# A change to a kernel

A Trainium2 kernel in raw Bass. Each change is traced through the code before it is run; then its result is given, and at the end why.

## The inputs

From the reference program:

~~~python
D_MODEL = 1024
BATCH = 1
SEQ = 256
DEPTH = 2
D_MIX = D_MODEL
D_ATTN = D_MIX // 2
D_CONV = D_MIX - D_ATTN
N_HEADS = 4
QK_NOPE = 128
QK_ROPE = 64
V_HEAD = D_ATTN // N_HEADS
Q_LORA = 256
KV_LORA = 128
CONV_WIDTH = 3
D_IN = Q_LORA + KV_LORA + QK_ROPE + 3 * D_CONV
ROPE_BASE = 10000.0
Q_BLOCK = 128
D_FF = 2816
N_EXPERTS = 8
TOP_K = 2
D_FF_EXPERT = 3584
N_DENSE = (DEPTH + 1) // 2
N_MOE = DEPTH // 2
RMS_EPS = 1e-6
LN_EPS = 1e-5
DEEPNORM_ALPHA = (2 * DEPTH) ** 0.25
DEEPNORM_BETA = (8 * DEPTH) ** -0.25
ADA_INIT_SCALE = 0.1
kernel_name = "hybrid_mla_shortconv_moe_deepnorm_adaln"
_drawn_inputs = setup_inputs
def setup_inputs(seed: int = 0) -> dict:
    key = jax.random.key(seed)
    ks = iter(jax.random.split(key, 32))
    nrm = lambda shape, std: jax.random.normal(next(ks), shape, jnp.float32) * std
    gain = lambda shape: 1.0 + nrm(shape, 0.01)
    L = DEPTH
    x = nrm((BATCH, SEQ, D_MODEL), 1.0)
    c = nrm((BATCH, D_MODEL), 1.0)
    positions = (jnp.arange(SEQ, dtype=jnp.int32)[None, :]
                 + jax.random.randint(next(ks), (BATCH, 1), 0, 1024, dtype=jnp.int32))
    b_ada = nrm((L, 6, D_MODEL), 0.01)
    b_ada = b_ada.at[:, 2].add(1.0).at[:, 5].add(1.0).reshape(L, 6 * D_MODEL)
    return {
        "x": x,
        "c": c,
        "positions": positions,
        "w_in": nrm((L, D_MODEL, D_IN), D_MODEL ** -0.5),
        "q_norm_g": gain((L, Q_LORA)),
        "kv_norm_g": gain((L, KV_LORA)),
        "w_uq": nrm((L, Q_LORA, N_HEADS * (QK_NOPE + QK_ROPE)), Q_LORA ** -0.5),
        "w_ukv": nrm((L, KV_LORA, N_HEADS * (QK_NOPE + V_HEAD)), KV_LORA ** -0.5),
        "conv_w": nrm((L, CONV_WIDTH, D_CONV), CONV_WIDTH ** -0.5),
        "mix_norm_g": gain((L, D_MIX)),
        "w_o": nrm((L, D_MIX, D_MODEL), D_MIX ** -0.5 * DEEPNORM_BETA),
        "w_ada": nrm((L, D_MODEL, 6 * D_MODEL), D_MODEL ** -0.5 * ADA_INIT_SCALE),
        "b_ada": b_ada,
        "ln1_g": gain((L, D_MODEL)),
        "ln1_b": nrm((L, D_MODEL), 0.01),
        "ln2_g": gain((L, D_MODEL)),
        "ln2_b": nrm((L, D_MODEL), 0.01),
        "ffn_w_gate": nrm((N_DENSE, D_MODEL, D_FF), D_MODEL ** -0.5),
        "ffn_w_up": nrm((N_DENSE, D_MODEL, D_FF), D_MODEL ** -0.5),
        "ffn_w_down": nrm((N_DENSE, D_FF, D_MODEL), D_FF ** -0.5 * DEEPNORM_BETA),
        "moe_router_w": nrm((N_MOE, D_MODEL, N_EXPERTS), D_MODEL ** -0.5),
        "moe_router_b": nrm((N_MOE, N_EXPERTS), 0.01),
        "moe_w_gate": nrm((N_MOE, N_EXPERTS, D_MODEL, D_FF_EXPERT), D_MODEL ** -0.5),
        "moe_w_up": nrm((N_MOE, N_EXPERTS, D_MODEL, D_FF_EXPERT), D_MODEL ** -0.5),
        "moe_w_down": nrm((N_MOE, N_EXPERTS, D_FF_EXPERT, D_MODEL), D_FF_EXPERT ** -0.5 * DEEPNORM_BETA),
    }
def setup_inputs(seed=0):
    import zlib
    import numpy as np
    out = dict(_drawn_inputs(seed))
    spreads = {}
    factors = {'q_norm_g': 6.894,
     'kv_norm_g': 8.0,
     'mix_norm_g': 8.0,
     'ln1_g': 2.713,
     'ln2_g': 3.415,
     'moe_router_b': 31.567,
     'ln2_b': 2.863}
    for name, (base, spread) in spreads.items():
        noise = np.random.default_rng([zlib.crc32(name.encode()), seed]).standard_normal(out[name].shape)
        drawn = base * np.exp(spread * noise) if base else spread * noise
        out[name] = __import__('jax').numpy.asarray(drawn.astype(out[name].dtype))
    for name, factor in factors.items():
        out[name] = (out[name] * factor).astype(out[name].dtype)
    return out
~~~

## The kernel

This version passes the check below. Parts that the changes do not touch are left out, as marked.

~~~python
from contextlib import ExitStack
import numpy as np
import concourse.bass as bass
from concourse import mybir
F32 = mybir.dt.float32
F32R = mybir.dt.float32r
I32 = mybir.dt.int32
ALU = mybir.AluOpType
ACT = mybir.ActivationFunctionType
AX_X = mybir.AxisListType.X
P = 128
D = 1024
KC = D // P
T = 256
TT = T // P
L = 2
HEADS, NOPE, ROPE, VH = 4, 128, 64, 128
HALF = ROPE // 2
# ... lines 19 to 21 left out
CC = D_CONV // P
FF = 2816
FF_STEPS = FF // 256
E = 8
FE = 3584
E_STEPS = FE // 512
# ... lines 28 to 30 left out
ALPHA = float((2 * L) ** 0.25)
# ... lines 32 to 37 left out
UNIT = 1024
SRING = 4
HEAD = 4
SCATTER_BANKS = ((5, 6), (7, 2))
GATE_BANKS = (0, 7)
FF_UNITS = 6 * FF_STEPS
E_UNITS = 12 * E_STEPS
# ... lines 45 to 64 left out
        scale = 2.0 ** (bits - 1 - np.floor(np.log2(abs(rest))))
        part = float(np.floor(rest * scale) / scale)
# ... lines 67 to 70 left out
def ff_first_unit(s):
    return 0 if s == 0 else 4 + 6 * (s - 1)
def moe_first_unit(j):
    return 0 if j == 0 else 8 + 12 * (j - 1)
def trunk(nc, a, out):
    with ExitStack() as ctx:
        def sb(name, shape, dt=F32, stack=ctx):
            return stack.enter_context(nc.sbuf_tensor(name, shape, dt))
        sems = {}
        def sem(name):
            sems[name] = ctx.enter_context(nc.semaphore(name))
            return sems[name]
        ps = ctx.enter_context(nc.psum_tensor("ps", [P, 8, 512], F32))
# ... lines 84 to 87 left out
        x_sb = sb("x_sb", [P, TT, D])
        yv = sb("yv", [P, TT, D])
        h_t = sb("h_t", [P, KC, T])
        ln_g = sb("ln_g", [P, D])
        ln_b = sb("ln_b", [P, D])
        gate1 = sb("gate1", [P, D])
        gate2 = sb("gate2", [P, D])
# ... lines 95 to 100 stand in the diff
        before = sb("before", [P, P])
        slot_no = sb("slot_no", [P, P])
# ... lines 103 to 114 left out
        eps = sb("eps", [P, 3])
        stats = sb("stats", [P, TT, 2, 6])
        meanvar = sb("meanvar", [P, TT, 2])
        std = sb("std", [P, TT])
        rstd = sb("rstd", [P, TT])
# ... lines 120 to 123 left out
        grr = sb("grr", [P, 2, TT])
# ... lines 125 to 158 left out
        v_sb = sb("v_sb", [P, TT, HEADS * VH], stack=mix)
        gb_t = sb("gb_t", [P, CC, T], stack=mix)
        gc_t = sb("gc_t", [P, CC, T], stack=mix)
        cu = sb("cu", [P, CC, T + 2], stack=mix)
# ... lines 163 to 165 left out
        rp_q = cv[:, :, :].rearrange("p k (t h r) -> p k t h r", t=TT, h=HEADS)
        p0 = zn[:, :, :].rearrange("p t n -> p (t n)")[:, 0:HEADS * P].rearrange("p (h s) -> p h s", h=HEADS)
# ... lines 168 to 174 stand in the diff
        h_lo = sb("h_lo", [P, KC, T], F32R, ff)
        sil = sb("sil", [P, 512], stack=ff)
        hid_hi = sb("hid_hi", [P, 512], F32R, ff)
        hid_lo = sb("hid_lo", [P, 512], F32R, ff)
        hid = h_t[:, 4:8, P:T]
# ... lines 180 to 191 left out
        unit_hi, unit_lo, unit_used = sem("unit_hi"), sem("unit_lo"), sem("unit_used")
        prm_loaded, x_loaded, ln_loaded, rt_loaded = (sem("prm_loaded"), sem("x_loaded"), sem("ln_loaded"),
# ... lines 194 to 198 left out
        xn_ready, fold_ready = sem("xn_ready"), sem("fold_ready")
        x_ready, xt_mm, ht_ready = sem("x_ready"), sem("xt_mm"), sem("ht_ready")
        ht2_ready, h_hi_ready, h_lo_ready = sem("ht2_ready"), sem("h_hi_ready"), sem("h_lo_ready")
# ... lines 202 to 215 left out
        attn_mm, attn_sq, attn_scaled, ya_mm = sem("attn_mm"), sem("attn_sq"), sem("attn_scaled"), sem("ya_mm")
        var_ready, std_ready = sem("var_ready"), sem("std_ready")
# ... lines 218 to 222 left out
        sel_ready, selt_mm, selt_ready = sem("sel_ready"), sem("selt_mm"), sem("selt_ready")
        xg_mm, xg_ready, xg_hi_ready, xg_lo_ready = (sem("xg_mm"), sem("xg_ready"), sem("xg_hi_ready"),
# ... lines 225 to 230 stand in the diff
        def strip_src(l, n):
            vec, kh = n // 2, n % 2
            return a["w_ada"][l][kh * 512:(kh + 1) * 512, vec * D:(vec + 1) * D].rearrange("(c p) n -> p c n", p=P)
        def win_src(l, lo, hi):
            return a["w_in"][l][:, lo:hi].rearrange("(c p) n -> p c n", p=P)
# ... lines 236 to 246 left out
        for l in range(L):
# ... lines 248 to 259 left out
                load_ada(l, n)
# ... lines 261 to 267 stand in the diff
                        cols = slice(s * 256, (s + 1) * 256)
                        loads.append((("gu", s), [
                            (0, 2048, KC, a["ffn_w_gate"][0][:, cols].rearrange("(c p) n -> p c n", p=P)),
                            (2048, 4096, KC, a["ffn_w_up"][0][:, cols].rearrange("(c p) n -> p c n", p=P))],
                            (unit_used, ff_first_unit(s) + 4)))
# ... lines 273 to 289 left out
        def low_of(name):
            return low[place_of[name]][:, :]
# ... lines 292 to 300 left out
        for j in range(E_STEPS + 1):
            if j < E_STEPS:
# ... lines 303 to 308 stand in the diff
            base = PRM_AT[name] + l * dict(SMALL)[name] + k
# ... lines 310 to 312 left out
        def _(sp):
            sp.dma_start(c_col[:, :], a["c"].rearrange("a (k p) -> p (a k)", p=P),
                         allow_slow_non_contiguous=True).then_inc(c_loaded, 16)
            for n, (name, parts, _) in enumerate(loads):
# ... lines 317 to 319 left out
                for lo, hi, chunks, src in parts:
                    dst = raw[n % RING][:, lo:hi].rearrange("p (c n) -> p c n", c=chunks)
                    sp.dma_start(dst, src).then_inc(half_full[n] if n < EARLY and lo == 0 else slot_full[n % RING], 16)
                if name == ("ada", 0, 1):
                    for t in range(TT):
                        sp.dma_start(x_sb[:, t, :], a["x"][0, t * P:(t + 1) * P, :]).then_inc(x_loaded, 16)
# ... lines 326 to 381 left out
        def _(act):
            count = [0]
            def link(ins):
                count[0] += 1
                ins.then_inc(act_order, 1)
                act.wait_ge(act_order, count[0])
            def ada_init(k):
                if k >= 2:
                    act.wait_ge(bank7_full, bank7(("ada", (k - 2) // VECS, (k - 2) % VECS,
                                                   1 if (k - 2) % VECS in GATES else 0)) + 1)
                act.activation(ada_acc[:, k % 2, :], ada_bias[:, :], ACT.Copy, scale=ident[:, k:k + 1]).then_inc(ada_set, 1)
            def drain_ada(l, vec, part=0):
                use = bank7(("ada", l, vec, part))
                act.wait_ge(bank7_full, use + 1)
                if vec in GATES:
                    act.activation((gate1 if vec == 2 else gate2)[:, part * 512:(part + 1) * 512], ps[:, 7, :],
                                   ACT.Copy).then_inc(bank7_free, 1)
                else:
                    row = {0: 0, 1: 1, 3: 2, 4: 3}[vec]
                    one = vec in (1, 4)
                    act.activation(modc[:, l, row, :], ps[:, 7, 0:KC], ACT.Identity,
                                   bias=ones[:, 0:1] if one else eps[:, 2:3]).then_inc(bank7_free, 1)
# ... lines 404 to 428 stand in the diff
                for dst, src in ((ln_g, a[f"ln{k % 2 + 1}_g"]), (ln_b, a[f"ln{k % 2 + 1}_b"])):
                    act.dma_start(dst[:, :], src[k // 2:k // 2 + 1, :].to_broadcast([P, D])).then_inc(ln_loaded, 16)
            act.wait_ge(bias_zero, 1)
            act.dma_start(ada_bias[0:L * VECS, :], a["b_ada"].rearrange("l (v n) -> (l v) n", n=D)).then_inc(bias_loaded, 16)
# ... lines 433 to 447 left out
            act.wait_ge(bank7_full, bank7("params") + 1)
# ... lines 449 to 455 stand in the diff
                for t in range(TT):
                    act.wait_ge(za_mm, TT * l + t + 1)
                    act.activation(v_sb[:, t, 0:Q_LORA], ps[:, 4 + t, 0:Q_LORA], ACT.Square,
                                   accum_out=ssq[:, 0, t:t + 1])
                    act.activation(v_sb[:, t, Q_LORA:Q_LORA + KV_LORA], ps[:, 4 + t, Q_LORA:Q_LORA + KV_LORA], ACT.Square,
# ... lines 461 to 463 left out
                act.activation(rms[:, 1, :], ssq[:, 1, :], ACT.Sqrt, scale=1.0 / KV_LORA, bias=eps[:, 0:1]).then_inc(rms_ready, 1)
                act.wait_ge(zb_mm, l + 1)
                act.activation(gb_t[:, :, :].rearrange("p c t -> p (c t)"), ps[:, 0:2, :].rearrange("p b n -> p (b n)"),
                               ACT.Copy).then_inc(gb_ready, 1)
                ln_rows(2 * l)
                act.wait_ge(zc_mm, l + 1)
                act.activation(gc_t[:, :, :].rearrange("p c t -> p (c t)"), ps[:, 2:4, :].rearrange("p b n -> p (b n)"),
                               ACT.Copy).then_inc(gc_ready, 1)
# ... lines 472 to 502 left out
                for t in range(TT):
                    act.wait_ge(yc_mm, TT * l + t + 1)
                    for half, bank in enumerate(((0, 1), (3, 6))[t]):
                        e = act.activation(yv[:, t, half * 512:(half + 1) * 512], ps[:, bank, :], ACT.Copy,
                                           scale=grr[:, 0, t:t + 1])
# ... lines 508 to 513 left out
                act.activation(p_t0[:, :, 0:P], ps[:, 0, :].rearrange("p (h q) -> p h q", h=HEADS), ACT.Copy).then_inc(pt_ready, 1)
                act.wait_ge(pt_mm, 3 * l + 3)
                act.activation(p_t1[:, :, :], ps[:, 3, :].rearrange("p (h q) -> p h q", h=HEADS), ACT.Copy).then_inc(pt_ready, 1)
# ... lines 517 to 520 left out
                act.activation(sq[:, 2:4, :], ps[:, 4, :].rearrange("p (h q) -> p h q", h=2), ACT.Square).then_inc(attn_sq, 1)
# ... lines 522 to 528 stand in the diff
                if s >= 1:
                    act.wait_ge(hid_done, s)
                act.activation(sil[:, :], ps[:, 0, :], ACT.Silu).then_inc(silu_done, 1)
            def ff_hid(s):
                act.wait_ge(hid_done, s + 1)
                if s >= 1:
                    act.wait_ge(unit_used, ff_first_unit(s + 1))
                act.activation(hid_hi[:, :].rearrange("p (f n) -> p f n", f=4), hid, ACT.Copy).then_inc(hid_hi_ready, 1)
            def ff_unit(name, lo, u):
                if lo == 0:
                    wait_load(act, name)
                if u >= SRING:
                    act.wait_ge(unit_used, u - SRING + 1)
                act.activation(w_hi[:, u % SRING, :], slot_of(name)[:, lo:lo + UNIT], ACT.Copy).then_inc(unit_hi, 1)
            def drain_ff_ada(i):
                l, n = FF_ADA[i][1:]
# ... lines 545 to 557 stand in the diff
                        drain_ff_ada(s - 1)
                    u += 4
                if s >= 1:
                    for k in range(2):
                        ff_unit(("dn", s - 1), k * UNIT, u + k)
                if s == FF_STEPS:
                    ff_hid(s - 1)
                    drain_ff_ada(s - 1)
                if s < FF_STEPS:
# ... lines 567 to 575 stand in the diff
                    act.wait_ge(slot_full[moe_slot(m)], moe_full(i, m))
                act.wait_ge(unit_used, i * E_UNITS + (FF_UNITS + k - SRING + 1))
                act.activation(w_hi[:, (FF_UNITS + k) % SRING, :],
# ... lines 579 to 584 stand in the diff
                act.wait_ge(xg_mm, i + 1)
                for c in range(KC // 2):
                    e = act.activation(xg[:, c, :], ps[:, 5, c * P:(c + 1) * P], ACT.Identity,
                                       scale=modf[:, 3, 1, c:c + 1], bias=modf[:, 3, 0, c:c + 1])
                e.then_inc(xg_ready, 1)
                act.wait_ge(xg_ready, i + 1)
                act.activation(xg_hi[:, 0:KC // 2, :], xg[:, 0:KC // 2, :], ACT.Copy).then_inc(xg_hi_ready, 1)
            gathered(0)
            def item(i, head, tail):
# ... lines 594 to 617 left out
                act.wait_ge(unit_used, i * E_UNITS + (FF_UNITS + E_UNITS))
                for half in range(2):
                    act.activation(y_hi[half], ps[:, 3 + half, :].rearrange("p (f n) -> p f n", f=4), ACT.Copy).then_inc(y_ready, 1)
# ... lines 621 to 628 left out
            def overflow(r):
                with act.If(n_items > E + r):
                    item(E + r, False, False)
# ... lines 632 to 638 stand in the diff
            def link(ins):
                count[0] += 1
                ins.then_inc(dve_order, 1)
                dve.wait_ge(dve_order, count[0])
            def ada_part(l, n, first, last):
# ... lines 644 to 646 left out
                for c in range(first, last):
# ... lines 648 to 660 left out
                    ins = dve.scalar_tensor_tensor(acc, w[:, c, :], c_act[:, 4 * kh + c:4 * kh + c + 1], acc, ALU.mult, ALU.add)
                    if c < (2 if k < EARLY else 3):
                        link(ins)
                    else:
# ... lines 665 to 690 stand in the diff
                scale = modc[:, l, row + 1, :]
                dve.tensor_tensor(modf[:, v, 1, :], prm_col((v - 1) // 2, name + "_g", 0, KC), scale, ALU.mult)
# ... lines 693 to 715 stand in the diff
            for n in range(4):
                ada(0, n)
            def residual(k, t):
                dst = x_res[:, t, :] if k == 2 else x_sb[:, t, :]
                dve.wait_ge(xn_ready, TT * k + t + 1)
                dve.wait_ge(ln_loaded, 32 * (k + 1))
                if k == 2:
                    link(dve.scalar_tensor_tensor(dst, yv[:, t, :], ALPHA, ln_g[:, :], ALU.mult, ALU.mult))
                    dve.scalar_tensor_tensor(dst, ln_b[:, :], ALPHA, dst, ALU.mult, ALU.add).then_inc(x_ready, 1)
                else:
                    link(dve.tensor_tensor(dst, yv[:, t, :], ln_g[:, :], ALU.mult))
                    dve.tensor_tensor(dst, dst, ln_b[:, :], ALU.add).then_inc(x_ready, 1)
            def angle_table():
# ... lines 729 to 731 left out
                for t in range(TT):
                    for k in range(2):
                        ins = dve.tensor_scalar(ang[:, k, t, :], freq[:, :], pos_f[:, t:t + 1], None, ALU.mult)
# ... lines 735 to 744 left out
            def rotate(dst1, dst2, x1, x2, cos, sin, tmp):
                dve.tensor_tensor(tmp[0], x1, cos, ALU.mult)
                dve.tensor_tensor(tmp[1], x2, sin, ALU.mult)
                dve.tensor_tensor(tmp[2], x2, cos, ALU.mult)
# ... lines 749 to 757 stand in the diff
                for t in range(TT):
# ... lines 759 to 823 left out
                for t in range(TT):
# ... lines 825 to 827 left out
                    for h in range(HEADS):
                        ins = dve.tensor_scalar(p[:, h, :], p[:, h, :], rden[:, t, h:h + 1], None, ALU.mult)
                    ins.then_inc(prob_ready, 1)
# ... lines 831 to 834 left out
                for h in range(HEADS):
                    ins = dve.tensor_scalar(a_t[:, h, :], ps[:, 2 + 2 * (h // 2), (h % 2) * T:(h % 2 + 1) * T],
                                            prm_col(l, "mix_norm_g", h), None, ALU.mult)
                ins.then_inc(attn_scaled, 1)
# ... lines 839 to 841 left out
                dve.wait_ge(bank7_free, bank7(("ada", l, 2, 1)) + 1)
                for t in range(TT):
                    link(dve.tensor_tensor(yv[:, t, :], yv[:, t, :], gate1[:, :], ALU.mult))
# ... lines 845 to 861 stand in the diff
                                  w_hi[:, u % SRING, :].bitcast(F32), ALU.subtract).then_inc(unit_lo, 1)
# ... lines 863 to 866 left out
            def hidden_lo(n, value):
                dve.wait_ge(hid_hi_ready, n + 1)
# ... lines 869 to 881 stand in the diff
                        ada_part(*FF_ADA[s][1:], k, k + 1)
                    u += 4
                if s >= 1:
                    for k in range(2):
                        ff_unit(("dn", s - 1), k * UNIT, u + k)
                if s in (2, 3):
                    residual(0, s - 2)
                if s < FF_STEPS:
                    if s >= 1:
                        dve.wait_ge(hid_lo_ready, s)
# ... lines 892 to 908 stand in the diff
                dve.wait_ge(unit_hi, i * E_UNITS + (FF_UNITS + k + 1))
# ... lines 910 to 922 stand in the diff
                ins = dve.max(top[:, t, :], logit[:, t, :])
            link(ins)
            for t in range(TT):
                dve.tensor_scalar(expo[:, t, :], logit[:, t, :], top[:, t, 0:1], None, ALU.subtract).then_inc(rel_ready, 1) \
                    if t == TT - 1 else dve.tensor_scalar(expo[:, t, :], logit[:, t, :], top[:, t, 0:1], None, ALU.subtract)
                dve.tensor_scalar(above[:, t, :], logit[:, t, :], top[:, t, 1:2], None, ALU.is_gt)
                ins = dve.tensor_scalar(pads[:, 0, t, E:], logit[:, t, :], top[:, t, 1:2], None, ALU.is_equal)
# ... lines 930 to 937 left out
            for t in range(TT):
                ins = dve.scalar_tensor_tensor(chosen[:, t, :], pads[:, 1, t, E:], n_above[:, t:t + 1],
# ... lines 940 to 1088 left out
        def _(pe):
# ... lines 1090 to 1118 left out
                m.then_inc(bank7_full, 1)
            def warm(n, bank, l):
# ... lines 1121 to 1158 stand in the diff
                def channels(name, bank):
                    wait_load(pe, name)
# ... lines 1161 to 1262 left out
                for h in range(HEADS):
                    bank, o = 2 + 2 * (h // 2), (h % 2) * T
# ... lines 1265 to 1276 left out
                oa = slot_of(("oa", l)).rearrange("p (c n) -> p c n", c=4)
# ... lines 1278 to 1328 stand in the diff
                    ff_rows(s, 0, 0)
# ... lines 1330 to 1332 left out
                    ff_rows(s, 1, 1)
                else:
                    ff_ada(s - 1, 0)
# ... lines 1336 to 1353 stand in the diff
            pe.matmul(ps[:, 4, 64 + E:64 + 2 * E], ones[:, :], chosen[:, 0, :], start=False, stop=True)
# ... lines 1355 to 1366 left out
            def item(i, head, tail):
# ... lines 1368 to 1372 left out
                def rows(j, what, bank):
                    for k in range(4):
                        hi, lo = unit(moe_first_unit(j) + 4 * what + k)
# ... lines 1376 to 1462 left out
~~~

## The check

Each version is built for the chip and then run in the instruction-level simulator with its race detector on. The run must end, and the outputs must be finite and agree with the reference within bounds. A version can fail by a data race, a semaphore race, a deadlock, NaN or inf, wrong values, a read of memory that it has not written, or a refusal by the build. The simulator fills memory that was never written with NaN and refuses most reads of bytes that still belong to an earlier tile.

## Change 1, to the kernel above

~~~diff
--- before.py
+++ after.py
@@ -95,6 +95,7 @@
         ada_acc = sb("ada_acc", [P, 2, D])
         ada_bias = sb("ada_bias", [P, D])
         c_col = sb("c_col", [P, KC])
+        att_tmp = sb("att_tmp", [P, D])
         ident = sb("ident", [P, P])
         ones = sb("ones", [P, P])
         causal = sb("causal", [P, P])
@@ -168,7 +169,6 @@
         p1, cv_t, a_t = gb_t, gc_t, cv
         p_t0, p_t1 = qn_t, kn_t[:, :, 0:P]
         sq = h_t[:, 0:CC, :]
-        att_tmp = (v_sb[:, :, :].rearrange("p t n -> p (t n)"), gb_t[:, :, :].rearrange("p c t -> p (c t)"))
         ff = ExitStack()
         w_hi = sb("w_hi", [P, SRING, UNIT], F32R, ff)
         h_hi = sb("h_hi", [P, KC, T], F32R, ff)
@@ -225,6 +225,7 @@
                                                      sem("xg_lo_ready"))
         y_ready, y_lo_ready, scatter_mm, acc_ready = (sem("y_ready"), sem("y_lo_ready"), sem("scatter_mm"),
                                                       sem("acc_ready"))
+        ff_mm = sem("ff_mm")
         res_added, z_ready = sem("res_added"), sem("z_ready")
         xg2_ready, xg2_hi = sem("xg2_ready"), sem("xg2_hi")
         out_done = sem("out_done")
@@ -261,7 +262,7 @@
             load_pe(("oc", l), [(0, SLOT, 4, a["w_o"][l][512:1024, :].rearrange("(c p) n -> p c n", p=P))],
                     (yc_mm, TT * (l + 1)))
             load_pe(("oa", l), [(0, SLOT, 4, a["w_o"][l][0:512, :].rearrange("(c p) n -> p c n", p=P))],
-                    (ya_mm, TT * (l + 1)))
+                    (ya_mm, 2 * TT * (l + 1)))
             if l == 0:
                 for s in range(FF_STEPS + 1):
                     if s < FF_STEPS:
@@ -303,6 +304,16 @@
                 e_loads += [("g", j), ("u", j)]
             if j >= 1:
                 e_loads.append(("d", j - 1))
+        HT, HT2 = (0, 8, 20, 32), (0, 8, 12, 16)
+        ACT_C, DVE_C = (0, 1, 2, 3), (4, 5, 6, 7)
+        def chunk_ready(v, t, c):
+            if v >= 1 and t == 0:
+                return ht_ready, HT[v] + c + 1
+            if c in ACT_C:
+                return ht_ready, HT[v] + (8 if v else 4 * t) + ACT_C.index(c) + 1
+            return ht2_ready, HT2[v] + (0 if v else 4 * t) + DVE_C.index(c) + 1
+        def side(h, b):
+            return h[:, 4 * b:4 * b + 4, P:T]
         def bank7(use):
             return BANK7.index(use)
         def prm_col(l, name, k=0, n=1):
@@ -404,25 +415,27 @@
                 k = l * VECS + vec
                 if part == (1 if vec in GATES else 0) and k + 2 < L * VECS:
                     ada_init(k + 2)
-            def modulate(v, l, row, last):
+            def modulate(v, l, row, last, t):
                 if v == 0:
                     act.wait_ge(bank7_free, bank7(last) + 1)
                     shift, scale = modc[:, l, row, :], modc[:, l, row + 1, :]
                 else:
                     act.wait_ge(fold_ready, v)
                     shift, scale = modf[:, v, 0, :], modf[:, v, 1, :]
-                for n, c0 in enumerate((0, 4)):
-                    act.wait_ge(xt_mm, KC * v + c0 + 2)
-                    for c in (c0, c0 + 1):
-                        act.activation(h_t[:, c, :], ps[:, c // 2, (c % 2) * T:(c % 2) * T + T], ACT.Identity,
-                                       scale=scale[:, c:c + 1], bias=shift[:, c:c + 1]).then_inc(ht_ready, 1)
-                    if v == 1:
-                        act.wait_ge(ht_ready, KC // 2 * v + 2 * n + 2)
-                        act.activation(h_hi[:, c0:c0 + 2, :], h_t[:, c0:c0 + 2, :], ACT.Copy).then_inc(h_hi_ready, 1)
-            def layer_std(k):
-                for t in range(TT):
-                    act.wait_ge(var_ready, TT * k + t + 1)
-                    act.activation(std[:, t:t + 1], meanvar[:, t, 1:2], ACT.Sqrt, bias=eps[:, 1:2]).then_inc(std_ready, 1)
+                tok = slice(t * P, (t + 1) * P)
+                for c in range(KC) if v >= 1 and t == 0 else ACT_C:
+                    act.wait_ge(xt_mm, TT * KC * v + KC * t + (c | 3) + 1)
+                    act.activation(h_t[:, c, tok], ps[:, 2 * t + c // 4, (c % 4) * P:(c % 4 + 1) * P], ACT.Identity,
+                                   scale=scale[:, c:c + 1], bias=shift[:, c:c + 1]).then_inc(ht_ready, 1)
+                if v == 1:
+                    act.wait_ge(ht_ready, HT[v] + (8 if t == 0 else 12))
+                    if t == 0:
+                        act.activation(h_hi[:, :, tok], h_t[:, :, tok], ACT.Copy).then_inc(h_hi_ready, 1)
+                    else:
+                        act.activation(side(h_hi, 0), side(h_t, 0), ACT.Copy).then_inc(h_hi_ready, 1)
+            def layer_std(k, t):
+                act.wait_ge(var_ready, TT * k + t + 1)
+                act.activation(std[:, t:t + 1], meanvar[:, t, 1:2], ACT.Sqrt, bias=eps[:, 1:2]).then_inc(std_ready, 1)
             def ln_rows(k):
                 if k >= 1:
                     act.wait_ge(x_ready, TT * k)
@@ -449,7 +462,14 @@
             act.activation(prm[:, :], ps[:, 7, 0:PRM], ACT.Copy).then_inc(bank7_free, 1)
             drain_ada(0, 1)
             def mixer(l):
-                modulate(2 * l, l, 0, ("ada", l, 1, 0))
+                if l == 0:
+                    modulate(0, 0, 0, ("ada", 0, 1, 0), 0)
+                    modulate(0, 0, 0, ("ada", 0, 1, 0), 1)
+                else:
+                    layer_std(1, 0)
+                    modulate(2, 1, 0, None, 0)
+                    layer_std(1, 1)
+                    modulate(2, 1, 0, None, 1)
                 if l == 0:
                     act.wait_ge(angles, 1)
                     act.activation(trig[:, :, :, :], ang[:, :, :, :], ACT.Sin).then_inc(trig_ready, 1)
@@ -522,7 +542,6 @@
                 act.wait_ge(bank7_full, bank7(("ssq_attn", l)) + 1)
                 act.activation(gstd[:, 1, :], ps[:, 7, 0:TT], ACT.Sqrt, scale=1.0 / 512,
                                bias=eps[:, 0:1]).then_inc(bank7_free, 1)
-                layer_std(2 * l)
             mixer(0)
             def ff_silu(s):
                 act.wait_ge(unit_used, ff_first_unit(s) + 4)
@@ -545,13 +564,18 @@
                 if n % 2:
                     for part in range(2 if n // 2 in GATES else 1):
                         drain_ada(l, n // 2, part)
-            ff_unit(("gu", 0), 0, 0)
-            modulate(1, 0, 2, None)
+            for k in range(4):
+                ff_unit(("gu", 0), k * UNIT, k)
+            layer_std(0, 0)
+            modulate(1, 0, 2, None, 0)
+            layer_std(0, 1)
+            modulate(1, 0, 2, None, 1)
             for s in range(FF_STEPS + 1):
                 u = ff_first_unit(s)
                 if s < FF_STEPS:
-                    for k in range(1 if s == 0 else 0, 4):
-                        ff_unit(("gu", s), k * UNIT, u + k)
+                    for k in range(4):
+                        if s >= 1:
+                            ff_unit(("gu", s), k * UNIT, u + k)
                         if s >= 1 and k == 2:
                             ff_hid(s - 1)
                     if s >= 1:
@@ -567,9 +591,7 @@
                     ff_silu(s)
                 if s == 4:
                     ln_rows(1)
-            layer_std(1)
             mixer(1)
-            modulate(3, 1, 2, None)
             def moe_hi(i, k):
                 m = k // 4
                 if k % 4 == 0:
@@ -579,6 +601,10 @@
                                raw[moe_slot(m)][:, (k % 4) * UNIT:(k % 4 + 1) * UNIT], ACT.Copy).then_inc(unit_hi, 1)
             for k in range(HEAD):
                 moe_hi(0, k)
+            layer_std(2, 0)
+            modulate(3, 1, 2, None, 0)
+            layer_std(2, 1)
+            modulate(3, 1, 2, None, 1)
             act.wait_ge(rel_ready, 1)
             act.activation(expo[:, :, :], expo[:, :, :], ACT.Exp).then_inc(expo_ready, 1)
             def gathered(i):
@@ -632,7 +658,8 @@
                     if r + 1 < OVER:
                         overflow(r + 1)
             overflow(0)
-            layer_std(3)
+            layer_std(3, 0)
+            layer_std(3, 1)
         @block.vector
         def _(dve):
             count = [0]
@@ -665,26 +692,29 @@
                         ins.then_inc(ada_summed, 1)
             def ada(l, n):
                 ada_part(l, n, 0, 4)
-            def modulate(v, l, row, last):
+            def modulate(v, l, row, last, t):
                 if v == 0:
                     dve.wait_ge(bank7_free, bank7(last) + 1)
                     shift, scale = modc[:, l, row, :], modc[:, l, row + 1, :]
                 else:
                     shift, scale = modf[:, v, 0, :], modf[:, v, 1, :]
-                for n, c0 in enumerate((2, 6)):
-                    dve.wait_ge(xt_mm, KC * v + c0 + 2)
-                    for c in (c0, c0 + 1):
-                        dve.tensor_scalar(h_t[:, c, :], ps[:, c // 2, (c % 2) * T:(c % 2) * T + T],
-                                          scale[:, c:c + 1], shift[:, c:c + 1], ALU.mult,
-                                          ALU.add).then_inc(ht2_ready, 1)
-                    if v == 1:
-                        dve.wait_ge(ht2_ready, KC // 2 * v + 2 * n + 2)
-                        link(dve.tensor_copy(h_hi[:, c0:c0 + 2, :], h_t[:, c0:c0 + 2, :]))
-                        for c1 in (c0, c0 - 2):
-                            if c1 == c0 - 2:
-                                dve.wait_ge(h_hi_ready, n + 1)
-                            dve.tensor_tensor(h_lo[:, c1:c1 + 2, :], h_t[:, c1:c1 + 2, :],
-                                              h_hi[:, c1:c1 + 2, :].bitcast(F32), ALU.subtract).then_inc(h_lo_ready, 1)
+                tok = slice(t * P, (t + 1) * P)
+                for c in DVE_C:
+                    dve.wait_ge(xt_mm, TT * KC * v + KC * t + (c | 3) + 1)
+                    dve.tensor_scalar(h_t[:, c, tok], ps[:, 2 * t + c // 4, (c % 4) * P:(c % 4 + 1) * P],
+                                      scale[:, c:c + 1], shift[:, c:c + 1], ALU.mult, ALU.add).then_inc(ht2_ready, 1)
+                if v == 1:
+                    dve.wait_ge(ht2_ready, HT2[v] + 4)
+                    link(dve.tensor_copy(side(h_hi, 1), side(h_t, 1)))
+                    for b in (1, 0):
+                        if b == 0:
+                            dve.wait_ge(h_hi_ready, 2)
+                        dve.tensor_tensor(side(h_lo, b), side(h_t, b), side(h_hi, b).bitcast(F32),
+                                          ALU.subtract).then_inc(h_lo_ready, 1)
+            def first_lo():
+                dve.wait_ge(h_hi_ready, 1)
+                dve.tensor_tensor(h_lo[:, :, 0:P], h_t[:, :, 0:P], h_hi[:, :, 0:P].bitcast(F32),
+                                  ALU.subtract).then_inc(h_lo_ready, 1)
             def fold(v):
                 l, row, name = v // 2, 2 * (v % 2), ("ln1", "ln2")[(v - 1) % 2]
                 dve.wait_ge(bank7_free, bank7(("ada", l, (1, 4)[v % 2], 0)) + 1)
@@ -693,23 +723,19 @@
                 link(dve.tensor_tensor(modf[:, v, 0, :], prm_col((v - 1) // 2, name + "_b", 0, KC), scale, ALU.mult))
                 dve.tensor_tensor(modf[:, v, 0, :], modf[:, v, 0, :], modc[:, l, row, :], ALU.add).then_inc(fold_ready, 1)
                 dve.wait_ge(fold_ready, v)
-            def layer_norm(k, gated):
-                for t in range(TT):
-                    y = yv[:, t, :]
-                    gated(t)
-                    if k == 1:
-                        link(dve.scalar_tensor_tensor(y, x_sb[:, t, :], ALPHA, y, ALU.mult, ALU.add))
-                    for half in range(2):
-                        ins = dve.bn_stats(stats[:, t, half, :], yv[:, t, half * 512:(half + 1) * 512])
-                    link(ins)
-                    dve.bn_aggr(meanvar[:, t, :], stats[:, t, :, :]).then_inc(var_ready, 1)
-                for t in range(TT):
-                    y = yv[:, t, :]
-                    dve.wait_ge(var_ready, TT * k + t + 1)
-                    dve.wait_ge(std_ready, TT * k + t + 1)
-                    link(dve.reciprocal(rstd[:, t:t + 1], std[:, t:t + 1]))
-                    ins = dve.tensor_scalar(y, y, meanvar[:, t, 0:1], rstd[:, t:t + 1], ALU.subtract, ALU.mult)
-                    ins.then_inc(xn_ready, 1)
+            def layer_norm(k, t, gated):
+                for half in range(2):
+                    cols = slice(half * 512, (half + 1) * 512)
+                    gated(t, half, cols)
+                    ins = dve.bn_stats(stats[:, t, half, :], yv[:, t, cols])
+                link(ins)
+                dve.bn_aggr(meanvar[:, t, :], stats[:, t, :, :]).then_inc(var_ready, 1)
+            def normalise(k, t):
+                y = yv[:, t, :]
+                dve.wait_ge(var_ready, TT * k + t + 1)
+                dve.wait_ge(std_ready, TT * k + t + 1)
+                link(dve.reciprocal(rstd[:, t:t + 1], std[:, t:t + 1]))
+                dve.tensor_scalar(y, y, meanvar[:, t, 0:1], rstd[:, t:t + 1], ALU.subtract, ALU.mult).then_inc(xn_ready, 1)
             dve.memset(cu[:, :, 0:2], 0.0)
             dve.wait_ge(consts, 1)
             dve.wait_ge(c_ready, 1)
@@ -749,9 +775,10 @@
                 link(dve.tensor_tensor(tmp[3], x1, sin, ALU.mult))
                 dve.tensor_tensor(dst1, tmp[0], tmp[1], ALU.subtract)
                 return dve.tensor_tensor(dst2, tmp[2], tmp[3], ALU.add)
-            def mixer(l):
-                modulate(2 * l, l, 0, ("ada", l, 1, 0))
+            def mixer(l, between, behind):
                 if l == 0:
+                    modulate(0, 0, 0, ("ada", 0, 1, 0), 0)
+                    modulate(0, 0, 0, ("ada", 0, 1, 0), 1)
                     angle_table()
                 dve.wait_ge(rms_ready, l + 1)
                 link(dve.reciprocal(rrms[:, :, :], rms[:, :, :]))
@@ -845,17 +872,23 @@
                     link(dve.scalar_tensor_tensor(yv[:, t, :], x_sb[:, t, :], ALPHA, yv[:, t, :], ALU.mult, ALU.add))
                 dve.wait_ge(bank7_free, bank7(("ssq_attn", l)) + 1)
                 link(dve.reciprocal(grr[:, 1, :], gstd[:, 1, :]))
-                def gated(t):
-                    dve.wait_ge(ya_mm, TT * l + t + 1)
-                    b = (0, 5)[t]
-                    tmp = att_tmp[t]
-                    link(dve.scalar_tensor_tensor(tmp, ps[:, b:b + 2, :].rearrange("p b n -> p (b n)"),
-                                                  grr[:, 1, t:t + 1], gate1[:, :], ALU.mult, ALU.mult))
-                    link(dve.tensor_tensor(yv[:, t, :], yv[:, t, :], tmp, ALU.add))
+                def gated(t, half, cols):
+                    dve.wait_ge(ya_mm, 2 * TT * l + 2 * t + half + 1)
+                    link(dve.scalar_tensor_tensor(att_tmp[:, cols], ps[:, (0, 5)[t] + half, :], grr[:, 1, t:t + 1],
+                                                  gate1[:, cols], ALU.mult, ALU.mult))
+                    link(dve.tensor_tensor(yv[:, t, cols], yv[:, t, cols], att_tmp[:, cols], ALU.add))
                 fold(2 * l + 1)
-                layer_norm(2 * l, gated)
-            dve.wait_ge(x_loaded, 16 * TT)
-            mixer(0)
+                between(0)
+                between(1)
+                layer_norm(2 * l, 0, gated)
+                normalise(2 * l, 0)
+                between(2)
+                between(3)
+                layer_norm(2 * l, 1, gated)
+                if l == 0:
+                    first_lo()
+                normalise(2 * l, 1)
+                behind()
             def ff_unit(name, lo, u):
                 dve.wait_ge(unit_hi, u + 1)
                 dve.tensor_tensor(low_of(name)[:, lo:lo + UNIT], slot_of(name)[:, lo:lo + UNIT],
@@ -869,13 +902,13 @@
                 dve.tensor_tensor(hid_lo[:, :].rearrange("p (f n) -> p f n", f=4), value,
                                   hid_hi[:, :].bitcast(F32).rearrange("p (f n) -> p f n", f=4),
                                   ALU.subtract).then_inc(hid_lo_ready, 1)
-            ff_unit(("gu", 0), 0, 0)
-            modulate(1, 0, 2, None)
+            dve.wait_ge(x_loaded, 16 * TT)
+            mixer(0, lambda k: ff_unit(("gu", 0), k * UNIT, k), lambda: modulate(1, 0, 2, None, 1))
             for s in range(FF_STEPS + 1):
                 u = ff_first_unit(s)
                 if s < FF_STEPS:
                     for k in range(4):
-                        if u + k > 0:
+                        if s >= 1:
                             ff_unit(("gu", s), k * UNIT, u + k)
                         if s >= 1 and k == 2:
                             hidden_lo(s - 1, hid)
@@ -892,17 +925,21 @@
                     hidden(s)
                 else:
                     hidden_lo(s - 1, hid)
-            dve.wait_ge(unit_used, FF_UNITS)
             dve.wait_ge(bank7_free, bank7(("ada", 0, 5, 1)) + 1)
-            def gated_ff(t):
-                link(dve.tensor_tensor(yv[:, t, :], ps[:, 3 + 2 * t:5 + 2 * t, :].rearrange("p b n -> p (b n)"),
-                                       gate2[:, :], ALU.mult))
+            def gated_ff(t, half, cols):
+                if t == 1 and half == 1:
+                    dve.wait_ge(unit_used, FF_UNITS)
+                else:
+                    dve.wait_ge(ff_mm, 2 * t + half + 1)
+                link(dve.tensor_tensor(yv[:, t, cols], ps[:, 3 + 2 * t + half, :], gate2[:, cols], ALU.mult))
+                link(dve.scalar_tensor_tensor(yv[:, t, cols], x_sb[:, t, cols], ALPHA, yv[:, t, cols], ALU.mult, ALU.add))
             fold(2)
             dve.wait_ge(x_ready, TT)
-            layer_norm(1, gated_ff)
+            for t in range(TT):
+                layer_norm(1, t, gated_ff)
+                normalise(1, t)
             dve.memset(cu[:, :, 0:2], 0.0)
-            mixer(1)
-            modulate(3, 1, 2, None)
+            modulate(2, 1, 0, None, 1)
             def moe_lo(i, k):
                 m = k // 4
                 q = (FF_UNITS + k) % SRING
@@ -910,13 +947,12 @@
                 part = slice((k % 4) * UNIT, (k % 4 + 1) * UNIT)
                 dve.tensor_tensor(low[moe_slot(m)][:, part], raw[moe_slot(m)][:, part],
                                   w_hi[:, q, :].bitcast(F32), ALU.subtract).then_inc(unit_lo, 1)
+            mixer(1, lambda k: moe_lo(0, k), lambda: modulate(3, 1, 2, None, 1))
             for ap in (pads[:], cnt[:]):
                 dve.memset(ap, 0.0)
             dve.memset(place[:, :, ITEMS:], -1.0)
             dve.memset(share[:, :, ITEMS:], 0.0)
             dve.tensor_copy(e_no[:, :], slot_no[:, 0:E])
-            for k in range(HEAD):
-                moe_lo(0, k)
             dve.wait_ge(logit_mm, 1)
             link(dve.tensor_copy(logit[:, :, :], ps[:, 4, 0:TT * E].rearrange("p (t e) -> p t e", t=TT)))
             for t in range(TT):
@@ -1121,38 +1157,38 @@
                 pe.wait_ge(bank7_free, bank7(("ada", l, 2, 0)) + 1)
                 for _ in range(n):
                     pe.matmul(ps[:, bank, :], ident[:, :], gate1[:, 0:512], start=True, stop=True)
-            def turn_input(v):
+            def turn_input(v, t):
                 x = yv if v >= 1 else x_sb
                 if v >= 1:
-                    pe.wait_ge(xn_ready, TT * v)
+                    pe.wait_ge(xn_ready, TT * (v - 1) + t + 1)
                 else:
                     pe.wait_ge(x_loaded, 16 * TT)
                 for c in range(KC):
-                    for t in range(TT):
-                        o = (c % 2) * T + t * P
-                        m = pe.transpose(ps[:, c // 2, o:o + P], x[:, t, c * P:(c + 1) * P], ident[:, :])
-                    m.then_inc(xt_mm, 1)
+                    o = (c % 4) * P
+                    pe.transpose(ps[:, 2 * t + c // 4, o:o + P], x[:, t, c * P:(c + 1) * P], ident[:, :]).then_inc(xt_mm, 1)
             pe.wait_ge(consts, 1)
             pe.wait_ge(ident_ready, 1)
             ada(0, 0)
             use_bank7("params")
             pe.wait_ge(prm_loaded, 16 * PRM_LOADS)
             pe.transpose(ps[:, 7, 0:PRM], prm_rows[:, :], ident[0:PRM, 0:PRM]).then_inc(bank7_full, 1)
-            turn_input(0)
+            turn_input(0, 0)
+            turn_input(0, 1)
             for _ in range(4):
                 pe.matmul(ps[:, 4, :], ident[:, :], x_sb[:, 0, 0:512], start=True, stop=True)
             ada(0, 1)
             def mixer(l):
                 if l >= 1:
-                    warm(11, 2, 1)
-                    turn_input(2 * l)
+                    warm(2, 2, 1)
+                    turn_input(2, 0)
                 wait_load(pe, ("wa", l))
                 wa = slot_of(("wa", l))[:, 0:KC * ZA].rearrange("p (c n) -> p c n", c=KC)
-                order = (0, 2, 1, 3, 4, 6, 5, 7)
+                order = ((0, 4, 1, 5, 2, 6, 3, 7), range(KC))[l]
                 for t in range(TT):
                     for n, c in enumerate(order):
-                        if t == 0:
-                            pe.wait_ge(ht2_ready if c % 4 >= 2 else ht_ready, KC * l + n // 2 + 1)
+                        if l == 1 and t == 0 and n == 6:
+                            turn_input(2, 1)
+                        pe.wait_ge(*chunk_ready(2 * l, t, c))
                         m = pe.matmul(ps[:, 4 + t, 0:ZA], h_t[:, c, t * P:(t + 1) * P], wa[:, c, :],
                                       start=(n == 0), stop=(n == KC - 1))
                     m.then_inc(za_mm, 1)
@@ -1278,51 +1314,72 @@
                 for t in range(TT):
                     for half in range(2):
                         for c in range(4):
+                            if t == 1 and half == 1 and c == 2:
+                                turn_input(2 * l + 1, 0)
                             m = pe.matmul(ps[:, (0, 5)[t] + half, :], a_t[:, c, t * P:(t + 1) * P],
                                           oa[:, c, half * 512:(half + 1) * 512], start=(c == 0), stop=(c == 3))
-                    m.then_inc(ya_mm, 1)
+                        m.then_inc(ya_mm, 1)
             def three(o, x_hi, x_lo, hi, lo, first, last):
                 pe.matmul(o, x_lo, hi, start=first, stop=False, skip_group_check=True)
                 pe.matmul(o, x_hi, lo, start=False, stop=False, skip_group_check=True)
                 return pe.matmul(o, x_hi, hi, start=False, stop=last, skip_group_check=True)
             mixer(0)
-            warm(6, 4, 0)
-            turn_input(1)
-            warm(3, 4, 0)
-            def ff_rows(s, what, bank):
+            def ff_rows(s, what, bank, toks=((0, T),), release=True):
                 for k in range(2):
-                    if s == 0 and what == 0:
-                        pe.wait_ge(h_lo_ready, 2 * k + 2)
                     u = ff_first_unit(s) + 2 * what + k
                     pe.wait_ge(unit_lo, u + 1)
                     hi = w_hi[:, u % SRING, :].rearrange("p (c n) -> p c n", c=4)
                     at = (2 * what + k) * UNIT
                     lo = low_of(("gu", s))[:, at:at + UNIT].rearrange("p (c n) -> p c n", c=4)
-                    for f in range(2):
-                        for c in range(4):
-                            cc, cols = 4 * k + c, slice(f * P, (f + 1) * P)
-                            m = three(ps[:, bank, f * T:(f + 1) * T], hi[:, c, cols], lo[:, c, cols],
-                                      h_hi[:, cc, :], h_lo[:, cc, :], k == 0 and f == 0 and c == 0,
-                                      k == 1 and f == 1 and c == 3)
-                    m.then_inc(unit_used, 1)
+                    for b, e in toks:
+                        for f in range(2):
+                            for c in range(4):
+                                cc, cols = 4 * k + c, slice(f * P, (f + 1) * P)
+                                m = three(ps[:, bank, f * T + b:f * T + e], hi[:, c, cols], lo[:, c, cols],
+                                          h_hi[:, cc, b:e], h_lo[:, cc, b:e], b == 0 and k == 0 and f == 0 and c == 0,
+                                          e == T and k == 1 and f == 1 and c == 3)
+                    if release:
+                        m.then_inc(unit_used, 1)
             def ff_down(s):
                 pe.wait_ge(hid_lo_ready, s + 1)
-                for f in range(2):
-                    u = (ff_first_unit(s + 1) + 4 if s < FF_STEPS - 1 else FF_UNITS - 2) + f
+                last = s == FF_STEPS - 1
+                def part(f, t, half):
+                    u = (FF_UNITS - 2 if last else ff_first_unit(s + 1) + 4) + f
                     pe.wait_ge(unit_lo, u + 1)
+                    x = slice(f * T + t * P, f * T + (t + 1) * P)
+                    cols = slice(half * 512, (half + 1) * 512)
+                    return three(ps[:, 3 + 2 * t + half, :], hid_hi[:, x], hid_lo[:, x], w_hi[:, u % SRING, cols],
+                                 low_of(("dn", s))[:, f * UNIT + half * 512:f * UNIT + (half + 1) * 512],
+                                 s == 0 and f == 0, last and f == 1)
+                if last:
                     for t in range(TT):
-                        x = slice(f * T + t * P, f * T + (t + 1) * P)
                         for half in range(2):
-                            cols = slice(half * 512, (half + 1) * 512)
-                            m = three(ps[:, 3 + 2 * t + half, :], hid_hi[:, x], hid_lo[:, x], w_hi[:, u % SRING, cols],
-                                      low_of(("dn", s))[:, f * UNIT + half * 512:f * UNIT + (half + 1) * 512], s == 0 and f == 0, s == FF_STEPS - 1 and f == 1)
-                    m.then_inc(unit_used, 1)
+                            for f in range(2):
+                                m = part(f, t, half)
+                            if t == 1 and half == 1:
+                                m.then_inc(unit_used, 2)
+                            else:
+                                m.then_inc(ff_mm, 1)
+                else:
+                    for f in range(2):
+                        for t in range(TT):
+                            for half in range(2):
+                                m = part(f, t, half)
+                        m.then_inc(unit_used, 1)
             def ff_ada(i, part):
                 l, n = FF_ADA[i][1:]
                 if n % 2 and (part == 0 or n // 2 in GATES):
                     ada(l, n // 2, part)
             for s in range(FF_STEPS + 1):
-                if s < FF_STEPS:
+                if s == 0:
+                    pe.wait_ge(h_lo_ready, 1)
+                    ff_rows(0, 0, 0, ((0, P),), False)
+                    turn_input(1, 1)
+                    ff_rows(0, 1, 1, ((0, P),), False)
+                    pe.wait_ge(h_lo_ready, 3)
+                    ff_rows(0, 0, 0, ((P, T),))
+                    ff_rows(0, 1, 1, ((P, T),))
+                elif s < FF_STEPS:
                     if s >= 1:
                         ff_ada(s - 1, 0)
                         pe.wait_ge(silu_done, s)
@@ -1336,18 +1393,17 @@
                 if s >= 1:
                     ff_down(s - 1)
             mixer(1)
-            warm(6, 4, 1)
-            turn_input(3)
-            pe.wait_ge(ht_ready, 2 * KC)
-            pe.wait_ge(ht2_ready, 2 * KC)
             pe.wait_ge(rt_loaded, 32)
             for t in range(TT):
                 o = ps[:, 4, t * E:(t + 1) * E]
+                if t == 1:
+                    turn_input(3, 1)
                 for c in range(KC):
+                    pe.wait_ge(*chunk_ready(3, t, c))
                     pe.matmul(o, h_t[:, c, t * P:(t + 1) * P], router_w[:, c, :], start=(c == 0), stop=False)
                 m = pe.matmul(o, ones[0:1, :], router_b[:, :], start=False, stop=True)
             m.then_inc(logit_mm, 1)
-            warm(3, 3, 1)
+            warm(2, 3, 1)
             pe.wait_ge(chosen_ready, 1)
             pe.matmul(ps[:, 4, 64:64 + E], before[:, :], chosen[:, 0, :], start=True, stop=True)
             pe.matmul(ps[:, 4, 64 + E:64 + 2 * E], before[:, :], chosen[:, 1, :], start=True, stop=False)
~~~

### Trace

1. Hunks in order.
- `att_tmp` becomes its own [P, D] buffer (4 KiB) instead of views of `v_sb` and `gb_t`.
- New semaphore `ff_mm`. The release of slot `("oa", l)` changes to `ya_mm` 2·TT·(l+1).
- New tables `HT`, `HT2` and `chunk_ready`, and a new view `side`.
- ACT: `modulate` and `layer_std` run per token tile. Units 0..3 and `moe_hi` precede the LayerNorm std.
- DVE: `modulate`, `layer_norm` and `normalise` run per tile. `first_lo` is new, and `between` callbacks carry weight-low units into the mixer.
- PE: `turn_input(v, t)` writes banks 2t and 2t+1. Transposes go inside the `oa`, `wa`, feed-forward and router loops. `ff_rows` has token ranges, and the last `ff_down` is reordered with a `unit_used` increment of 2.

2. Do the chunk counts agree? ACT increments `ht_ready` at v=0 by 4+4=8, at v=1 by 8+4 to reach 20, at v=2 to reach 32, and then v=3 starts at 32. This is `HT = (0, 8, 20, 32)`. DVE increments `ht2_ready` by 8 at v=0, then 4 per v, as only t=1 is called: 8, 12, 16. This is `HT2`. `chunk_ready(2, 1, 5)` is ht2 12+0+1+1=14, the second chunk of DVE's v=2. The h_hi waits are 8+8=16 for t=0 and 20 for t=1, and DVE's is 12. All are exact.

3. Is xt_mm exact? There are eight increments per turn, and the turns are issued in the order (0,0), (0,1), (1,0), (1,1), (2,0), (2,1), (3,0), (3,1). A reader waits for 16v+8t+(c|3)+1, so all four transposes of its bank are finished. ACT then reads bank 2t and DVE bank 2t+1. For t=0, v≥1, ACT alone reads both. PE may write bank 1 while ACT reads bank 0. The page on PSUM in the Trainium skill makes a collision a matter of the same bank and quadrant, so different banks are safe.

4. Does `turn_input(1, 0)` inside the `oa` loop overwrite live data? At t=1, half=1, c=2 the open group is in bank 6. The transposes go to banks 0 and 1, which held the t=0 product. DVE reads those in `gated(0, half, cols)`, then normalises and raises xn_ready to 1. PE waits for TT·0+0+1=1. For l=1 the value is 5, after `normalise(2, 0)`. The banks are free, and no `first_mm` touches bank 6.

5. Can that wait deadlock? DVE needs `between(0)` and `between(1)`, which wait for unit_hi 1 and 2. ACT issues those before `layer_std(0, 0)`, and units 0..3 have no ring wait. gated(0) needs ya_mm 1 and 2, which PE raises before the transpose. var_ready 1 lets ACT produce std_ready 1. DVE then does `between(2)`, `between(3)` and gated(1), which waits for ya_mm 3 and 4. PE can finish those after xn_ready 1. For l=1, `moe_hi(0, k)` needs slot data and unit_used up to 66, already reached. Which slot `("g", 0)` reuses stands in left-out lines. Its loading would have to hang on the current `oa` release to close a cycle, and nothing printed shows that.

6. Second tile at v=1. `first_lo` waits for h_hi_ready 1 and raises h_lo_ready to 1. ACT needs xt_mm 24, already issued. PE waits for h_lo_ready 1, multiplies columns 0:P, then `turn_input(1, 1)` waits for xn_ready 2. DVE's `normalise(0, 1)` follows `first_lo`, and std_ready 2 follows ACT's t=0 modulate. DVE's `behind` reads bank 3 and adds two low parts: h_lo_ready 3, as PE waits. There is no cycle.

7. Does the split accumulation survive? For bank 0, start is true only at b=0, k=0, f=0, c=0. The bank's bits are cleared once. The skill's page on PSUM says a matmul without `first_mm` overwrites where the bit is clear, so columns P:T of each f start fresh in the second pass. The transposes between passes write banks 2 and 3, so they clear nothing in banks 0 and 1. Bank 1 follows the same path. Earlier contents of both banks were consumed by ACT before h_hi_ready 1.

8. Are units released correctly? The first passes have `release=False`, and the second passes add 2+2=4. ACT's silu(0) waits for 4, and unit 4 in ring slot 0 waits for 1. A middle step s=5 is unchanged. The last `ff_down` uses units 64 and 65, and its closing matmul adds 2, giving 4+60+2=66=`FF_UNITS`. moe_hi k=0..3 waits for 63, 64, 65, 66. An increment of 2 on a compute instruction deviates from the summary "compute semaphores by 1". The waits tolerate the jump, and no printed builder check forbids it. A small refusal risk remains.

9. `ff_mm` goes 1, 2, 3 for banks 3, 4, 5. DVE waits for 2t+half+1, and for bank 6 for unit_used 66. PE writes another bank while DVE reads each finished one. `unit_lo` is waited inside each part. PSUM stays DVE's only tensor stream from that memory, with `gate2` in SBUF, so the operands are legal.

10. Layer 1 input. `turn_input(2, 0)` waits for xn_ready 3, after which banks 3 and 4 have been read. `wa` for t=0 writes bank 4. At n=6 `turn_input(2, 1)` waits for xn_ready 4 and writes banks 2 and 3. Bank 5 was read by gated_ff(1, 0) before that. Chunks c=0..5 come only from ACT, before its `layer_std(1, 1)`, so ACT advances. The t=1 product waits for every chunk, so later products find `h_t` whole and banks 0..3 drained.

11. Router. t=0 waits for ht_ready 33..40, then `turn_input(3, 1)` waits for xn_ready 6. The t=0 group has stopped, so the later start in bank 4 leaves its data. `warm(2, 3, 1)` writes bank 3 only after `chunk_ready(3, 1, 7)`, the last DVE read there.

12. Are same-engine dependencies held? Each gated multiply, each sum and the second bn_stats are passed to `link`. bn_aggr to normalise is covered by the var_ready wait, and reciprocal by `link`. `att_tmp` is written before each read, and its reuse follows a linked read. `fold` runs before gated_ff. `x_ready` TT precedes reads of the updated `x_sb`.

13. Does early writing of `w_hi` and `h_hi` hit mixer memory? The second `dve.memset(cu[:, :, 0:2], 0.0)` suggests ff and mix share bytes, and `att_tmp` was moved away. ACT writes `w_hi` after the `ssq_attn` read, when scores, values and probabilities have been consumed. Only `a_t` (`cv`) is still read by PE, its last two chunks even after `turn_input(1, 0)`. If `cv` lay under `w_hi` or `h_hi` this would be a data race. The allocation of `cv`, of `low` and any stack close are in left-out lines, so no overlap is shown. `h_lo` is written only after ya_mm 4, so it is safe.

14. Space grows by 4 KiB and the total cannot be formed. Left-out DVE lines at the end might call `layer_norm` for k=3, but none is printed.

15. Weighing: counters, banks and accumulation bits close, and no certain fault is found. The riskiest new access is the early ACT write into ff memory beside PE's `a_t` reads, left open by unseen layout. The riskiest printed one is the transpose into banks 0 and 1 inside the `oa` loop, closed by `pe.wait_ge(xn_ready, TT * (v - 1) + t + 1)`. The forecast is a pass, with a data race as the chief alternative.

Verdict before the run: it passes the check (chance of passing: 70 in 100).

### Result

The version passed the check. It also gave the right result on a Trainium2 chip.

## Why change 1 passed

A near version failed with a data race:

~~~text
RaceCondition: Single-core race (core 0)
WRITE(cu) without proper synchronization with prior op READ(hid_lo) which is PE instruction #1752, but this WRITE is only synchronized with PE instructions through #1751.
Prior Instruction I-7199 :  PE Matmult wait:S[unit_lo]>=65 out=[dt.float32@ps_set+1536:[[4096, 128], [1, 512]]] in=[dt.float32r@w_hi_set:[[4096, 128], [1, 512]], dt.float32r@hid_lo_set:[[512, 128], [1, 128]]] start_tensor_calc=False stop_tensor_calc=False tile_size=(128, 128) tile_position=(0, 0) 
Current Instruction I-3327 : DVE Memset wait:S[x_ready]>=2 out=[dt.float32@cu_set:[[1032, 128], [258, 4], [1, 2]]] mode=Const constant=0 
~~~

From that version to this one:

~~~diff
--- before.py
+++ after.py
@@ -936,8 +936,8 @@
             fold(2)
             dve.wait_ge(x_ready, TT)
-            dve.memset(cu[:, :, 0:2], 0.0)
             for t in range(TT):
                 layer_norm(1, t, gated_ff)
                 normalise(1, t)
+            dve.memset(cu[:, :, 0:2], 0.0)
             modulate(2, 1, 0, None, 1)
             def moe_lo(i, k):
~~~

The easiest break was the removal of `dve.wait_ge(unit_used, FF_UNITS)`, which stood in the old kernel before `dve.memset(cu[:, :, 0:2], 0.0)`. The message shows `cu` sharing bytes with `hid_lo`, which the last `ff_down` reads. With FF_STEPS = 11 and FF_UNITS = 66, that call waits for unit_lo 65 at u = 64 and writes bank 3 first (offset 1536 = 3 · 512). This is the blamed PE Matmult.

The near version put the memset after `dve.wait_ge(x_ready, TT)` and before the loop. That wait, printed as `wait:S[x_ready]>=2`, says nothing about the last `ff_down`, so its matmuls could still be reading `hid_lo`.

In this version the memset follows the loop. `gated_ff` at t = 1, half = 1 executes `dve.wait_ge(unit_used, FF_UNITS)`. The increment of 2 sits on the last matmul of the last `ff_down`, taking the count from 64 to 66. The Trainium skill's TensorE page says matmuls complete in program order, so that wait covers every earlier `hid_lo` read. The deciding rule, that an overwrite of shared bytes must be ordered after their last reader, comes from the message; the protecting wait comes from the code.

The trace in hindsight. Steps 8 and 9 came nearest: they establish that `unit_used` reaches 66 only with the closing matmul and that DVE waits for it at t = 1, half = 1. Step 13 noticed the `cu` memset as a hint of shared bytes, yet never placed it against the last `hid_lo` read, so the main risk went untested; step 15 ranked other accesses above it. Step 13's `cv` layout, step 5's reuse of slot ("g", 0), and step 14's space and any k = 3 call rested on left-out lines. The result settles in the simulator that these broke nothing, and that the increment of 2 is accepted; the chip also gave the right result.

To carry over. When one wait for a whole phase is split into per-part waits, list every later write that relied on it, including writes to buffers sharing bytes with the phase's operands, and check that each still follows the wait for the last reader.
